# A change to a kernel

A Trainium2 kernel in Tile. Each change is traced through the code before it is run; then its result is given, and at the end why.

## The inputs

From the reference program:

~~~python
D_MODEL = 1024
BATCH = 1
SEQ = 256
DEPTH = 1
RET_HEADS = 4
RET_DK = 128
RET_DV = 256
RET_CHUNK = 128
ROPE_BASE = 10000.0
ATT_PATTERNS = ((128, 1), (512, 4), (2048, 16))
ATT_GROUPS = 3
ATT_HEADS_PER_GROUP = 4
ATT_HEADS = ATT_GROUPS * ATT_HEADS_PER_GROUP
ATT_DH = 128
ATT_QBLOCK = 128
REL_BUCKETS = 32
REL_MAX_EXACT = REL_BUCKETS // 2
REL_MAX_DIST = 2048
N_EXPERTS = 32
TOP_K = 4
D_EXPERT = D_MODEL
SWIGLU_LIMIT = 7.0
SWIGLU_ALPHA = 1.702
MOE_BLOCK = 128
EPS = 1e-6
GN_EPS = 1e-5
RET_QK_W = RET_HEADS * RET_DK
RET_V_W = RET_HEADS * RET_DV
ATT_W = ATT_HEADS * ATT_DH
ATT_OUT_W = ATT_HEADS_PER_GROUP * ATT_DH
IN_SPLITS = (RET_QK_W, RET_QK_W, RET_V_W, RET_V_W, ATT_W, ATT_W, ATT_W, D_MODEL, D_MODEL)
IN_W = 9728
DEPTH_2 = 2
N_MIXERS = 2
HEAD_DIM = 64
N_MIX_HEADS = 12
W_MIX = N_MIX_HEADS * HEAD_DIM
N_MEM_HEADS = 4
W_MEM = N_MEM_HEADS * HEAD_DIM
N_MEM = 256
GMLP_CHUNK = 128
MOBA_BLOCK = 256
MOBA_TOPK = 3
MOBA_Q_BLOCK = 64
LN_EPS = 1e-5
def setup_inputs(seed=0):
    out = dict(first_inputs(seed))
    for name, value in second_inputs(seed + 1).items():
        if name != "x":
            out[name + "_2"] = value
    return out
def setup_inputs(seed=0):
    import zlib
    import numpy as np
    out = dict(_drawn_inputs(seed))
    spreads = {}
    factors = {'g_mix': 4.208,
     'rel_bias': 5.609,
     'g_ffn': 3.565,
     'b_router': 5.51,
     'b_mlp1': 8.0,
     'b_mlp2': 45.157,
     'g_final': 2.715,
     'a_ln_v_g_2': 89.906,
     'a_ln_v_b_2': 91.574,
     'a_b_s_2': 8.948,
     'mem_2': 2.758,
     'w_mem_kv_2': 2.694}
    for name, (base, spread) in spreads.items():
        noise = np.random.default_rng([zlib.crc32(name.encode()), seed]).standard_normal(out[name].shape)
        drawn = base * np.exp(spread * noise) if base else spread * noise
        out[name] = __import__('jax').numpy.asarray(drawn.astype(out[name].dtype))
    for name, factor in factors.items():
        out[name] = (out[name] * factor).astype(out[name].dtype)
    return out
~~~

## The kernel

This version passes the check below. Parts that the changes do not touch are left out, as marked.

~~~python
import math
from contextlib import ExitStack, contextmanager
import numpy as np
import concourse.bass as bass
import concourse.tile as tile
from concourse import mybir
F32 = mybir.dt.float32
F32R = mybir.dt.float32r
I32 = mybir.dt.int32
U32 = mybir.dt.uint32
AF = mybir.ActivationFunctionType
OP = mybir.AluOpType
AX = mybir.AxisListType
PSUM = bass.MemoryType.PSUM
P = 128
T = 256
D = 1024
NEG = -1e30
RMS_EPS = 1e-6
NORM_EPS = 1e-5
ALPHA = 4.0 ** 0.25
DFF = 2816
SLOTS = 64
def _bucket(dist):
    small = dist < 16
    ratio = np.log(np.maximum(dist, 1).astype(np.float32) / np.float32(16)) / np.float32(math.log(128.0))
    large = np.minimum(16 + (ratio * np.float32(16)).astype(np.int32), 31)
    return np.where(small, dist, large)
def constants():
# ... lines 30 to 35 left out
    c["slots"] = np.tile(np.arange(64) + 1, (P, 2))
    c["experts"] = np.tile(np.arange(32), (P, 1))
# ... lines 38 to 79 left out
    def __init__(self):
        self.halves = []
    def __getitem__(self, ix):
        n = self.halves[0].shape[1]
        return self.halves[ix[1] // n][(ix[0], ix[1] % n) + tuple(ix[2:])]
class Weights:
    def __init__(self, tc, raw, nraw):
        self.nc, self.raw, self.nraw = tc.nc, raw, nraw
        self.plan, self.tiles, self.split_tiles, self.loads = [], {}, {}, []
        self.loaded = self.done = self.taken = 0
        self.ahead = 0
        self.parts = None
        self.tc, self.base = tc, None
        self.behind = {}
        self.extra = {}
        self.direct = set()
    @contextmanager
    def urgent(self):
        assert self.base is None
        self.base = self.tc.cur_priority
        with self.tc.high_priority():
            yield
        self.base = None
    def add(self, key, ap, whole=False):
        self.plan.append((key, ap, whole))
    def load_to(self, n):
        first = n - self.nraw
        for i in sorted(self.extra):
            n += first <= i <= n
        while self.loaded < min(n, len(self.plan)):
            ap = self.plan[self.loaded][1]
            k, f = ap.shape[1], ap.shape[2]
            t = self.extra[self.loaded] if self.loaded in self.extra else self.raw.tile([P, 2048], F32, name="raw")
            v = t[:, :k * f].rearrange("p (k f) -> p k f", f=f)
            self.loads.append(self.nc.sync.dma_start(v, ap))
            self.tiles[self.loaded] = v
            self.loaded += 1
    def split_half(self, i, half):
        if i in self.direct:
            self.split_tiles[i] = self.tiles[i], None
            return
        with self.tc.high_priority(offset=0 if self.base is None else self.tc.cur_priority - self.base):
            self.split_now(i, half)
    def split_now(self, i, half):
# ... lines 124 to 126 left out
        hi = self.parts.tile([P, 1024], F32R, name="whi")[:, :k * f].rearrange("p (k f) -> p k f", f=f)
        lo = self.parts.tile([P, 1024], F32R, name="wlo")[:, :k * f].rearrange("p (k f) -> p k f", f=f)
        with ExitStack() as es:
            for o in self.behind.pop((i, half), ()):
                es.enter_context(self.tc.issue_after(o.ins))
            self.nc.scalar.activation(hi, w, AF.Copy)
            self.nc.vector.tensor_tensor(lo, w, hi.bitcast(F32), OP.subtract)
        for p, t in zip(self.split_tiles.setdefault(i, (Part(), Part())), (hi, lo)):
            p.halves.append(t)
    def split_to(self, n):
        i = self.taken
        while n > 0 and i < len(self.plan):
            if not self.plan[i][2]:
                for half in range(2):
                    if n > 0 and 2 * i + half >= self.done:
                        self.load_to(i + self.nraw)
                        self.split_half(i, half)
# ... lines 144 to 149 left out
    def next(self, key):
        assert self.plan[self.taken][0] == key, (self.plan[self.taken][0], key)
        self.taken += 1
        return self.taken - 1
    def take_whole(self, key):
        self.load_to(self.taken + self.nraw)
        return self.tiles.pop(self.next(key))
    def take(self, key):
        self.split_to(self.ahead)
        return self.split_tiles.pop(self.next(key))
def body(tc, A, out, offs, dbg):
    nc = tc.nc
    V, S, PE = nc.vector, nc.scalar, nc.tensor
    ctx = ExitStack()
    ps = ctx.enter_context(tc.tile_pool(name="ps", bufs=4, space=PSUM))
    keep = ctx.enter_context(tc.tile_pool(name="keep", bufs=1))
    raw = ctx.enter_context(tc.tile_pool(name="rawp", bufs=6))
    sm = ctx.enter_context(tc.tile_pool(name="small", bufs=2))
    scratch = ctx.enter_context(tc.tile_pool(name="scratch", bufs=1, space=bass.MemoryType.DRAM))
    def bank(tag):
        return ps.tile([P, 512], F32, name="bank_" + tag, tag=tag)
    W = Weights(tc, raw, 6)
    def kpf(ap, c0, w, k0=0, kn=8):
        return ap[k0 * P:(k0 + kn) * P, c0:c0 + w].rearrange("(k p) f -> p k f", p=P)
    def plan_nat(key, ap, c0, w=512, kt=8):
        for k0 in range(0, kt, 4):
            W.add((key, k0), kpf(ap, c0, w, k0, min(4, kt - k0)), key[0] == "ada")
    w_ada, w_in = A["w_ada"][0], A["w_in"][0]
    ada_late = []
    ada_late += [4, 5, 10, 11, 6, 7, 8, 9]
    stage = []
    def want(kind, *a):
        stage.append((kind,) + a)
        if kind == "nat":
            plan_nat(a[0], a[1], a[2], 512, a[3] if len(a) > 3 else 8)
        elif kind == "sq":
            W.add((a[0], 0), kpf(a[1], a[2], 256))
    def late_ada(n=1):
        for _ in range(n):
            if ada_late:
                j = ada_late.pop(0)
                plan_nat(("ada", j), w_ada, j * 512)
                stage.append(("ada", j))
    for n, js in ((0, (0, 2)), (4, (1, 3))):
        for j in js:
            plan_nat(("ada", j), w_ada, j * 512)
        for q, c0 in (("rq", 0), ("rk", 512)):
            W.add((q, n), kpf(w_in, c0, 512, n, 4))
    for n, c0 in (("rv0", 1024), ("rv1", 1536), ("rg0", 2048), ("rg1", 2560)):
        want("nat", n, w_in, c0)
    for hp in range(2):
        for g in range(3):
            for n, c0 in (("aq", 3072), ("ak", 4608), ("av", 6144)):
                want("sq", (n, g, hp), w_in, c0 + g * 512 + hp * 256)
            if hp == 0 and g:
                late_ada(2)
    for h in range(2):
        want("nat", f"ga{h}", w_in, 7680 + 512 * h)
        want("nat", f"wro{h}", A["w_ret_o"][0], 512 * h)
    late_ada(2)
    for h in range(2):
        want("nat", f"gb{h}", w_in, 8704 + 512 * h)
        want("nat", f"wao{h}", A["w_att_o"][0], 512 * h, 4)
        if h == 0:
# ... lines 214 to 217 left out
    def plan_mem(i, kv):
        for n in kv:
            W.add((("m" + n, i), 0), kpf(A["w_mem_kv_2"][i], 256 * (n == "v"), 256))
    w1, w2 = A["w_mlp1"][0], A["w_mlp2"][0]
    jobs = []
# ... lines 223 to 229 left out
    for kind, e, c in jobs:
        if kind == "c":
            plan_nat((kind, e, c), w1[e], c * 512)
        else:
            for k0 in (4 * c, 4 * c + 2):
                W.add(((kind, e, c), k0), kpf(w2[e], 0, D, k0, 2))
    a_in, b_in = A["a_w_in_2"][0], A["b_w_in_2"][0]
    plan_mem(0, "k")
    plan_nat("av0", a_in, 768)
    plan_mem(0, "v")
    W.add(("av1", 0), kpf(a_in, 1280, 256))
    W.add(("aqm", 0), kpf(a_in, 1536, 256))
    plan_mem(1, "kv")
    plan_nat("au0", a_in, 0)
    W.add(("au1", 0), kpf(a_in, 512, 256))
    ffn_jobs = [("f", 0)] + [j for q in range(1, 10) for j in (("f", q), ("o", q - 1))]
    ffn_jobs[-1:] = [("f", 10), ("o", 8), ("o", 9), ("o", 10)]
    def plan_rest(i):
        for k0 in (0, 4):
            for h in range(2):
                W.add((("mo", i, h), k0), kpf(A["w_mix_out_2"][i], h * 512, 512, k0, 4))
        for kind, j in ffn_jobs:
            if kind == "f":
                W.add((("fg", i, j), 0), kpf(A["w_ffn_in_2"][i], j * 256, 256))
                W.add((("fu", i, j), 0), kpf(A["w_ffn_in_2"][i], DFF + j * 256, 256))
            else:
                W.add((("fo", i, j), 0), kpf(A["w_ffn_out_2"][i], 0, D, 2 * j, 2))
    plan_rest(0)
    for n, j in (("bv", 0), ("bv", 1), ("bqm", 0), ("bq", 0), ("bk", 0), ("bq", 1), ("bk", 1), ("bv", 2), ("bq", 2), ("bk", 2)):
        key = n if n == "bqm" else (n, j)
        W.add((key, 0), kpf(b_in, ("bq", "bk", "bv", "bqm").index(n) * 768 + j * 256, 256))
    plan_rest(1)
    def copy_s(o, i, **kw):
        return S.activation(o, i, AF.Copy, **kw)
    def split(hi, lo, src):
        return copy_s(hi, src), V.tensor_tensor(lo, src, hi.bitcast(F32), OP.subtract)
    def gemm_nat(key, xh, xl, w=512, kt=8, last=False):
        pss = [bank("a") for _ in range(2)]
        n = {0: 0, 1: 0}
        tot = kt * 3
        def mm(tb, xx, wpart):
            PE.matmul(pss[tb][:, :w], xx, wpart, start=n[tb] == 0, stop=n[tb] == tot - 1)
            n[tb] += 1
        def one(tb, k0, hi, lo, ks):
            for k in ks:
                xs = slice(tb * P, tb * P + P)
                mm(tb, xh[:, k0 + k, xs], hi[:, k])
                mm(tb, xh[:, k0 + k, xs], lo[:, k])
                mm(tb, xl[:, k0 + k, xs], hi[:, k])
        if last:
            us = []
            for k0 in range(0, kt, 4):
                us.append((k0, W.take((key, k0))))
                W.ahead = 2
            for tb in range(2):
                for k0, (hi, lo) in us:
                    one(tb, k0, hi, lo, range(4))
        else:
            for k0 in range(0, kt, 4):
                hi, lo = W.take((key, k0))
                for ks in ((0, 1), (2, 3)):
                    for tb in range(2):
                        one(tb, k0, hi, lo, ks)
        return pss
    def gemm_t(key, xh, xl, tag="a"):
        hi, lo = W.take((key, 0))
        b = bank(tag)
        v = b.rearrange("p (a t) -> p a t", t=T)
        for m in range(2):
            ms = slice(m * P, m * P + P)
            for k in range(8):
                PE.matmul(v[:, m], hi[:, k, ms], xh[:, k], start=k == 0, stop=False)
                PE.matmul(v[:, m], hi[:, k, ms], xl[:, k], start=False, stop=False)
                PE.matmul(v[:, m], lo[:, k, ms], xh[:, k], start=False, stop=k == 7)
        return v
    def after(*ops):
        es_ = ExitStack()
        for o in ops:
            es_.enter_context(tc.issue_after(o.ins))
        return es_
    def rows_each(w, v, tb, xh, xl):
        hi, lo = w
        ts = slice(tb * P, tb * P + P)
        for k in range(8):
            PE.matmul(v[:, tb], xh[:, k, ts], hi[:, k], start=k == 0, stop=False)
            PE.matmul(v[:, tb], xh[:, k, ts], lo[:, k], start=False, stop=False)
            PE.matmul(v[:, tb], xl[:, k, ts], hi[:, k], start=False, stop=k == 7)
    def gemm_v(key, xh, xl):
        w = W.take((key, 0))
        v = bank("a").rearrange("p (a t) -> p a t", t=T)
        for tb in range(2):
            rows_each(w, v, tb, xh, xl)
        return v
    def rsqrt(x, scale, eps, n):
        z = sm.tile([P, 16], F32, name="rs_z")[:, :n]
        t = sm.tile([P, 16], F32, name="rs_t")[:, :n]
        y = sm.tile([P, 16], F32, name="rs_y", bufs=4)[:, :n]
        V.tensor_scalar(z, x, scale, eps, OP.mult, OP.add)
        V.tensor_scalar(y.bitcast(I32), z.bitcast(I32), -0.5, float(0x5F1FFFF9), OP.mult, OP.add)
        za = sm.tile([P, 2], F32, name="rs_za")
        for i, (a, b) in enumerate(((0.703952253, 1.68191411), (0.5 * (1 + 3.2e-7), 1.5 * (1 + 3.2e-7)))):
            if n == 1:
                V.tensor_scalar(za[:, i:i + 1], z, -a, None, OP.mult)
                V.scalar_tensor_tensor(t, y, za[:, i:i + 1], y, OP.mult, OP.mult)
            else:
                V.scalar_tensor_tensor(t, y, -a, y, OP.mult, OP.mult)
                V.tensor_tensor(t, t, z, OP.mult)
            V.scalar_tensor_tensor(y, t, b, y, OP.add, OP.mult)
        return y
    cm = keep.tile([P, A["c_main"].shape[1]], F32, name="cm")
    def con(n):
        o, w = offs[n]
        return cm[:, o:o + w]
    ident = con("ident")
    x = keep.tile([P, 2, D], F32, name="x")
    gtf = keep.tile([P, D], F32, name="gtf")
    b1w = keep.tile([P, D], F32, name="b1w", tag="kv0")
    b1r = keep.tile([P, D], F32R, name="b1r", tag="kv1")
    x_rows = A["x"][0].rearrange("(b p) d -> p b d", p=P)
    def dump(name, ap):
        if name in dbg:
            nc.sync.dma_start(dbg[name], ap)
    es = ExitStack()
    pa = ctx.enter_context(tc.tile_pool(name="pa", bufs=1))
    W.parts = ctx.enter_context(tc.tile_pool(name="parts", bufs=6))
    W.ahead = 2
    pda = es.enter_context(tc.tile_pool(name="pda", bufs=1))
    hh = pa.tile([P, 8, T], F32R, name="hh", tag="hh")
    hl = pa.tile([P, 8, T], F32R, name="hl", tag="hl")
    reth = pa.tile([P, 8, T], F32R, name="reth", tag="reth")
    retl = pa.tile([P, 8, T], F32R, name="retl", tag="retl")
    rows = pda.tile([32, P], F32, name="rows", tag="rows")
# ... lines 362 to 365 left out
    b12 = pda.tile([P, 512], F32, name="b12")
# ... lines 367 to 372 left out
    cols = pda.tile([P, 32], F32, name="cols")
    V.tensor_copy(cols, b[:, :32])
    cs = pda.tile([P, 8], F32, name="cs")
# ... lines 376 to 378 left out
    def ada_cols(j, on_pe):
        ev = pda.tile([P, 512], F32, name="ada_ev", bufs=2)
        b = bank("b")
        n = 0
        for k0 in (0, 4):
            w = W.take_whole((("ada", j), k0))
            for k in range(4):
                c = cs[:, k0 + k:k0 + k + 1]
                if k0 + k in on_pe:
                    for q in range(4):
                        PE.matmul(b[:, n * 4 + q:n * 4 + q + 1], w[:, k, q * P:(q + 1) * P], c, start=True, stop=True)
                    n += 1
                elif k0 + k == 0:
                    V.tensor_scalar(ev, w[:, k], c, None, OP.mult)
                else:
                    V.scalar_tensor_tensor(ev, w[:, k], c, ev, OP.mult, OP.add)
        for q in range(4):
            PE.matmul(b[:, n * 4 + q:n * 4 + q + 1], ev[:, q * P:(q + 1) * P], con("ones")[:, :1], start=True, stop=True)
        if not n:
            return b[:, :4]
        r = pda.tile([P, 4], F32, name="ada_r", bufs=2)
        V.reduce_sum(r, b[:, :n * 4 + 4].rearrange("p (n q) -> p q n", q=4), AX.X)
        return r
    def ada_bcast(j, dst):
        ev = pda.tile([P, 512], F32, name="ada_ev", bufs=2)
        V.tensor_scalar(ev, b12, ident[:, j:j + 1], None, OP.mult)
        for k0 in (0, 4):
            w = W.take_whole((("ada", j), k0))
            for k in range(4):
                V.scalar_tensor_tensor(ev, w[:, k], cs[:, k0 + k:k0 + k + 1], ev, OP.mult, OP.add)
        b = bank("b")
        PE.matmul(b, con("ones"), ev, start=True, stop=True)
        copy_s(dst[:, (j % 2) * 512:(j % 2) * 512 + 512], b)
    sh_c = pda.tile([P, 8], F32, name="sh_c")
    sc_c = pda.tile([P, 8], F32, name="sc_c")
    def ada_shift(k0, on_pe):
        ks = slice(k0, k0 + 4)
        V.tensor_tensor(sh_c[:, ks], ada_cols(k0 // 4, on_pe), b_sh[:, ks], OP.add)
    def ada_scale(k0, on_pe):
        ks = slice(k0, k0 + 4)
        V.tensor_tensor(sc_c[:, ks], ada_cols(2 + k0 // 4, on_pe), b_sc[:, ks], OP.add)
        V.tensor_tensor(sc_c[:, ks], sc_c[:, ks], gmix[:, ks], OP.mult)
    ada_shift(0, (3, 7))
    er = ExitStack()
    pr = er.enter_context(tc.tile_pool(name="pr", bufs=1, reuse_waits="tile"))
    rot = pr.tile([P, 2, 2, P], F32, name="rot")
    dec = pr.tile([P, 4, 3, P], F32, name="dec")
    flip = pda.tile([P, P], F32, name="flip", tag="rows")
    ssq = pda.tile([P, 2], F32, name="ssq")
    xn = pa.tile([P, 2, D], F32, name="xn", tag="reth")
    xnT = pa.tile([P, 8, T], F32, name="xnT", tag="retl")
    for tb in range(2):
        S.activation(xn[:, tb], x[:, tb], AF.Square, accum_out=ssq[:, tb:tb + 1])
    rstd = rsqrt(ssq, 1.0 / D, RMS_EPS, 2)
    for tb in range(2):
        S.activation(xn[:, tb], x[:, tb], AF.Copy, scale=rstd[:, tb:tb + 1])
    def transpose_to(src, tag, k0):
        b = bank(tag).rearrange("p (k t) -> p k t", t=T)
        for tb in range(2):
            for k in range(2):
                PE.transpose(b[:, k, tb * P:tb * P + P], src[:, tb, (k0 + k) * P:(k0 + k + 1) * P], ident)
        return b
    for k0 in range(0, 8, 2):
        b = transpose_to(xn, "b", k0)
        copy_s(xnT[:, k0:k0 + 2], b)
    banks = {n: [bank("a") for _ in range(2)] for n in ("rq", "rk")}
    hT = xn.rearrange("p b d -> p (b d)").rearrange("p (k t) -> p k t", t=T)
    for k0 in (0, 4):
        with tc.high_priority():
            if k0:
                ada_shift(k0, ())
            ada_scale(k0, () if k0 else (7,))
            for k in range(k0, k0 + 4):
                last_s = S.activation(hh[:, k], xnT[:, k], AF.Identity, scale=sc_c[:, k:k + 1], bias=sh_c[:, k:k + 1])
                V.tensor_scalar(hT[:, k], xnT[:, k], sc_c[:, k:k + 1], sh_c[:, k:k + 1], OP.mult, OP.add)
                if k % 2:
                    kk = slice(k - 1, k + 1)
                    last_v = V.tensor_tensor(hl[:, kk], hT[:, kk], hh[:, kk].bitcast(F32), OP.subtract)
        if k0:
            with tc.issue_after(W.loads[9].ins):
                nc.sync.dma_start(rot, A["c_rot"])
            with tc.issue_after(W.loads[-1].ins):
                nc.sync.dma_start(dec, A["c_dec"])
                nc.sync.dma_start(flip, A["c_flip"])
                nc.sync.dma_start(b12[:12], A["b_ada"][0].rearrange("(j f) -> j f", f=512))
                nc.sync.dma_start(cm[:, 2 * P:], A["c_main"][:, 2 * P:])
        for n in ("rq", "rk"):
            with ExitStack() as es_:
                es_.enter_context(tc.issue_after(last_v.ins))
                if n == "rk":
                    es_.enter_context(tc.issue_after(last_s.ins))
                hi, lo = W.take((n, k0))
            if n == "rk":
                W.ahead = 2 + 4 * (k0 // 4)
            for ks in ((0, 1), (2, 3)):
                for tb in range(2):
                    ts = slice(tb * P, tb * P + P)
                    for k in ks:
                        PE.matmul(banks[n][tb], hh[:, k0 + k, ts], hi[:, k], start=k0 + k == 0, stop=False)
                        PE.matmul(banks[n][tb], hl[:, k0 + k, ts], hi[:, k], start=False, stop=False)
                    for k in ks:
                        PE.matmul(banks[n][tb], hh[:, k0 + k, ts], lo[:, k], start=False, stop=k0 + k == 7)
    late = {}
    def ada_late_step(j):
        if j == 4:
            late["gta"] = pt.tile([P, D], F32, name="gta")
        if j == 6:
            late["ss"] = pa.tile([P, 2, D], F32, name="ss", tag="reth")
        ada_bcast(j, gtf if j >= 10 else late["gta"] if j < 6 else late["ss"][:, j // 2 - 3])
        if j >= 8 and j < 10:
            hs = slice(j % 2 * 512, j % 2 * 512 + 512)
            g = pt.tile([P, 512], F32, name="gff", tag="aqT" if j == 8 else "akT")
            nc.scalar.dma_start(g, A["g_ffn"][:, hs].to_broadcast([P, 512]))
            s2 = late["ss"][:, 1, hs]
            V.scalar_tensor_tensor(s2, s2, 1.0, g, OP.add, OP.mult)
    cb = pr.tile([35, 512], F32, name="cb", tag="rot_r")[:, :396]
    cb2 = pr.tile([35, 12], F32, name="cb2")
    nc.scalar.dma_start(cb, A["c_bias"])
# ... lines 497 to 500 left out
    fsb = pr.tile([12, 384], F32, name="fsb", tag="rsc", bufs=2)
    copy_s(fsb, fb[:12, :384])
    fdr = scratch.tile([12, 384], F32, name="fdr")
    nc.scalar.dma_start(fdr, fsb)
    qkT = {}
    for n in ("rq", "rk"):
        pss = banks[n]
        qkT[n] = pr.tile([P, 4, T], F32, name=n + "T")
        for tb in range(2):
            pv = pss[tb].rearrange("p (h a d) -> p h a d", h=4, a=2)
            r = pr.tile([P, 512], F32, name="rot_r", tag="rot_r")
            r2 = pr.tile([P, 512], F32, name="rot_r2", tag="rot_r2")
            r2v = r2.rearrange("p (h a d) -> p h a d", h=4, a=2)
            V.tensor_tensor(r.rearrange("p (h d) -> p h d", h=4), pss[tb].rearrange("p (h d) -> p h d", h=4),
                            rot[:, 0, tb][:, None, :].to_broadcast([P, 4, P]), OP.mult)
            for a in range(2):
                V.tensor_tensor(r2v[:, :, a], pv[:, :, 1 - a],
                                rot[:, 1, tb, a * 64:a * 64 + 64][:, None, :].to_broadcast([P, 4, 64]), OP.mult)
            V.tensor_tensor(r, r, r2, OP.add)
            b = bank("b")
            for h in range(4):
                PE.transpose(b[:, h * P:h * P + P], r[:, h * P:h * P + P], ident)
            copy_s(qkT[n][:, :, tb * P:tb * P + P], b.rearrange("p (h t) -> p h t", h=4))
    rv = pa.tile([P, 2, D], F32, name="rv", tag="x1")
    rg = pa.tile([P, 2, D], F32, name="rg", tag="x2")
    for h in range(2):
        pss = gemm_nat(f"rv{h}", hh, hl)
        for tb in range(2):
            copy_s(rv[:, tb, h * 512:h * 512 + 512], pss[tb])
    for h in range(2):
        pss = gemm_nat(f"rg{h}", hh, hl)
        for tb in range(2):
            S.activation(rg[:, tb, h * 512:h * 512 + 512], pss[tb], AF.Silu)
    def ret_heads(hp):
        scs = []
        for h in (2 * hp, 2 * hp + 1):
            b = bank("b")
            PE.matmul(b[:, :T], qkT["rk"][:, h, :P], qkT["rq"][:, h], start=True, stop=True)
            PE.matmul(b[:, T:T + P], qkT["rk"][:, h, P:], qkT["rq"][:, h, P:], start=True, stop=True)
            sc = pr.tile([P, 3, P], F32, name="rsc", tag="rsc", bufs=2)
            V.tensor_tensor(sc.rearrange("p a t -> p (a t)"), b[:, :384],
                            dec[:, h].rearrange("p a t -> p (a t)"), OP.mult)
            scs.append(sc)
        st = pr.tile([P, 4, 6], F32, name="rst", bufs=2)
        mv = pr.tile([P, 4, 2], F32, name="rmv", bufs=2)
        ys = []
        for tb in range(2):
            y = bank("b")
            for a in range(2):
                vs = slice((2 * hp + a) * 256, (2 * hp + a + 1) * 256)
                ya = y[:, a * 256:(a + 1) * 256]
                if tb == 0:
                    PE.matmul(ya, scs[a][:, 0], rv[:, 0, vs], start=True, stop=True)
                else:
                    PE.matmul(ya, scs[a][:, 1], rv[:, 0, vs], start=True, stop=False)
                    PE.matmul(ya, scs[a][:, 2], rv[:, 1, vs], start=False, stop=True)
                V.bn_stats(st[:, tb * 2 + a], ya)
                V.bn_aggr(mv[:, tb * 2 + a], st[:, tb * 2 + a])
            ys.append(y)
        rs = rsqrt(mv[:, :, 1], 1.0, NORM_EPS, 4)
        for tb in range(2):
            for a in range(2):
                i = tb * 2 + a
                vs = slice((2 * hp + a) * 256, (2 * hp + a + 1) * 256)
                V.tensor_scalar(rg[:, tb, vs], rg[:, tb, vs], rs[:, i:i + 1], None, OP.mult)
                V.scalar_tensor_tensor(rg[:, tb, vs], ys[tb][:, a * 256:(a + 1) * 256], mv[:, i, 0:1], rg[:, tb, vs],
# ... lines 567 to 570 left out
    for k0 in range(0, 8, 2):
# ... lines 572 to 575 left out
    pt = ea.enter_context(tc.tile_pool(name="pt", bufs=1, reuse_waits="tile"))
    M = {}
    att = pa.tile([P, 2, 4, T], F32R, name="att", tag="x2")
    atth, attl = att[:, 0], att[:, 1]
    def att_bias(hp):
        mm_ = pa.tile([P, 4, 2, T], F32, name="M", tag="x1")
        M[hp] = mm_[:, :3]
        mf = mm_[:, 3]
        for g in range(3):
            fap = fdr[g * 4 + 2 * hp:g * 4 + 2 * hp + 2]
            nc.scalar.dma_start(mf, bass.AP(tensor=fap.tensor, offset=fap.offset, ap=[[1, P], [384, 2], [1, T]]))
            b = bank("b").rearrange("p (g c) -> p g c", c=T)
            PE.matmul(b, flip, mf, start=True, stop=True)
            copy_s(M[hp][:, g], b)
    s0, s1, vt = {}, {}, {}
    def att_group(g, hp):
        if g == 0:
            att_bias(hp)
            vt[hp] = pt.tile([P, 3, 2, T], F32, name="avt", bufs=1)
            s_ = pt.tile([P, 2304], F32, name="s_", tag="s")
            s0[hp] = s_[:, :768].rearrange("p (a g k) -> p a g k", a=2, g=3)
            s1[hp] = s_[:, 768:].rearrange("p (a g k) -> p a g k", a=2, g=3)
        qT = pt.tile([P, 2, T], F32, name="aqT", bufs=1)
        kT = pt.tile([P, 2, T], F32, name="akT", bufs=1)
        v = gemm_t(("aq", g, hp), hh, hl)
        S.activation(qT, v, AF.Copy, scale=P ** -0.5)
        v = gemm_t(("ak", g, hp), hh, hl)
        copy_s(kT, v)
        for a in range(2):
# ... lines 605 to 608 left out
            V.tensor_tensor(s0[hp][:, a, g], b[:, T:T + P], M[hp][:, g, a, P:], OP.add)
        v = gemm_v(("av", g, hp), hh, hl)
        copy_s(vt[hp][:, g], v)
    def softmax(s):
        nm = sm.tile([P, 1], F32, name="nm", bufs=4)
        l = sm.tile([P, 1], F32, name="lsum", bufs=4)
        V.reduce_max(nm, s, AX.X, negate=True)
        S.activation(s, s, AF.Exp, bias=nm, accum_out=l)
        V.reciprocal(l, l)
        V.tensor_scalar(s, s, l, None, OP.mult)
    def att_softmax(hp):
        for a in range(2):
# ... lines 621 to 623 left out
            for g in range(3):
# ... lines 625 to 628 left out
                eT = pt.tile([P, 384], F32, name="eT", bufs=2)
# ... lines 630 to 635 left out
    def gate(n, h):
        pss = gemm_nat(f"{n}{h}", hh, hl)
        s = pt.tile([P, 2, 512], F32, name="sig", tag="sig")
        for tb in range(2):
            s_ = S.activation(s[:, tb], pss[tb], AF.Sigmoid)
        sig[n, h] = s
        return s_
    for st_ in stage:
# ... lines 644 to 648 left out
        if isinstance(n, tuple):
            if n[0] == "aq":
                att_group(n[1], n[2])
            if n[0] == "av" and n[1] == 2:
                att_softmax(n[2])
        elif n[:2] in ("ga", "gb"):
# ... lines 655 to 663 left out
        elif n[:3] == "wro":
            h = int(n[3])
            if h == 0:
                m1 = pt.tile([P, 2304], F32, name="m1", tag="s")[:, :2048].rearrange("p (b d) -> p b d", b=2)
            pss = gemm_nat(n, reth, retl)
            for tb in range(2):
                V.tensor_tensor(m1[:, tb, h * 512:h * 512 + 512], pss[tb], sig["ga", h][:, tb], OP.mult)
        elif n[:3] == "wao":
            h = int(n[3])
            pss = gemm_nat(n, atth, attl, kt=4)
            hs = slice(h * 512, h * 512 + 512)
            for tb in range(2):
                t = sig["gb", h][:, tb]
                V.tensor_tensor(t, pss[tb], t, OP.mult)
                V.tensor_tensor(m1[:, tb, hs], m1[:, tb, hs], t, OP.add)
        elif n[:2] == "wo":
            h = int(n[2])
            if h == 0:
                for k0 in range(0, 8, 2):
                    b = transpose_to(m1, "b", k0)
                    split(hh[:, k0:k0 + 2], hl[:, k0:k0 + 2], b)
                rt = pt.tile([P, 1536], F32, name="rt", tag="avt")
                h2 = pt.tile([P, 2304], F32, name="h2", tag="s")[:, :2048].rearrange("p (b d) -> p b d", b=2)
                ss2 = rt[:, :4].rearrange("p (b h) -> p b h", b=2)
            W.ahead = 6 - 2 * h
            pss = gemm_nat(n, hh, hl, last=h == 1)
            W.ahead = 6
            wo_t = pt.tile([P, 2, 512], F32, name="wo_t", tag="sig")
            hs = slice(h * 512, h * 512 + 512)
            with tc.high_priority():
                for tb in range(2):
# ... lines 695 to 704 left out
    W.direct = {first_b + i for i in (9,)}
    for i, tag in ((6, "x1"), (7, "x2")):
        W.extra[first_b + i] = pa.tile([P, 2048], F32, name="raw", tag=tag)
    W.load_to(first_b + 6)
    def small(p, *shape):
        n = int(np.prod(shape))
        v = rt[:p, rt_used[0]:rt_used[0] + n]
        rt_used[0] += n
        if len(shape) == 2:
            v = v.rearrange("p (a b) -> p a b", a=shape[0])
        if len(shape) == 3:
            v = v.rearrange("p (a b c) -> p a b c", a=shape[0], b=shape[1])
        return v
# ... lines 718 to 721 left out
    h2h = pa.tile([P, 2, D], F32R, name="h2h", tag="hh")
    h2l = pa.tile([P, 2, D], F32R, name="h2l", tag="hl")
    h2T = pa.tile([P, 8, T], F32, name="h2T", tag="retl")
# ... lines 725 to 733 left out
    with after(late["sq", 1]):
        S.activation(small(P, 1), ss2[:, 0, :1], AF.Exp)
    tss = [slice(0, P), slice(P, T)]
    copied = None
    for tb in range(2):
        rs = rsqrt(ss2[:, tb, 1:], 1.0 / D, ss2[:, tb, :1], 1)
        for h in range(2):
            hs = slice(h * 512, h * 512 + 512)
            scaled = V.scalar_tensor_tensor(h2[:, tb, hs], h2[:, tb, hs], rs, late["ss"][:, 0, hs], OP.mult, OP.add)
            b = bank("b").rearrange("p (k t) -> p k t", k=4)
            for k in range(4):
                PE.transpose(b[:, k], h2[:, tb, (4 * h + k) * P:(4 * h + k + 1) * P], ident)
            c_ = copy_s(h2T[:, 4 * h:4 * h + 4, tss[tb]], b)
            copied = copied if h else c_
        if tb:
            for t_, after_ in ((0, (late["sq", 1], scaled)), (1, (scaled, copied))):
# ... lines 750 to 756 left out
    for tb in range(2):
        Ls.append(bank("b")[:, :32])
        PE.transpose(Ls[tb], lts[:, tss[tb]], ident[:32, :32])
    for tb in range(2):
# ... lines 761 to 770 left out
    G = keep.tile([P, 2, 32], F32, name="G")
    R = keep.tile([P, 2, 32], F32, name="R")
# ... lines 773 to 781 left out
    for tb in range(2):
# ... lines 783 to 785 left out
    over = keep.tile([P, 2, 32], F32, name="over")
    ov_b = keep.tile([P, 8, 2], F32, name="ov_b")
    ov_g = keep.tile([P, 1, 31], F32, name="ov_g")
# ... lines 789 to 793 left out
    novi = keep.tile([1, 1], I32, name="novi")
# ... lines 795 to 798 left out
    for i, tag in ((8, "reth"), (9, "retl")):
        W.extra[first_b + i] = pa.tile([P, 2048], F32, name="raw", tag=tag)
    W.load_to(first_b + 6)
    GT = keep.tile([32, T], F32, name="GT")
    gb_ = bank("b")
    for tb in range(2):
# ... lines 805 to 809 left out
    pe = ee.enter_context(tc.tile_pool(name="pe", bufs=1, reuse_waits="tile"))
    ohs = {0: pe.tile([P, 2, 4, SLOTS], F32R, name="ohg")}
    b2 = pe.tile([P, D], F32, name="b2", tag="y")[:32]
    nc.sync.dma_start(b2, A["b_mlp2"][0])
    selb = {0: pe.tile([P, 2, 2, SLOTS], F32R, name="selb", bufs=2)}
    glu0 = pe.tile([P, 4, SLOTS], F32, name="glu")
    spread = {0: pe.tile([P, 2, 2, P], F32, name="spread")}
    lin0 = pe.tile([P, 4, SLOTS], F32, name="lin", bufs=2)
    us0 = pe.tile([P, 512], F32, name="us", tag="us", bufs=2)
    hg = {i: pe.tile([P, 2, 8, 2, SLOTS], F32R, name=f"hg{i}") for i in range(2)}
    first = {"us": us0, "glu": glu0, "lin": lin0}
    def tile_of(n, *shape):
        return first.pop(n) if n in first else pe.tile([P, *shape], F32, name=n, tag=n, bufs=1 if n == "glu" else 2)
    acc = pa.tile([P, 2, D], F32, name="acc", tag="reth")
    jh = con("halves")
    bsel = con("bsel").rearrange("p (e h q) -> p e h q", e=32, h=2)
    apk2 = pa.tile([P, 2, 8, 2, SLOTS], F32R, name="apk2", tag="retl")
    ys, apk, ebank = {}, {}, {}
    def gather(g, d):
        if d == 0:
            if g:
                ohs[g] = pe.tile([P, 2, 4, SLOTS], F32R, name="ohg")
# ... lines 832 to 834 left out
            for p_ in (2 * g, 2 * g + 1):
                if p_ not in hg:
                    pool, tag = (pa, "x1") if p_ % 3 == 2 else (pe, f"hg{p_ % 3}")
                    hg[p_] = pool.tile([P, 2, 8, 2, SLOTS], F32R, name=f"hg{p_ % 3}", tag=tag)
        b = bank("b").rearrange("p (a e s) -> p a e s", a=2, e=4)
# ... lines 840 to 842 left out
        for pr_ in range(2):
            copy_s(hg[2 * g + pr_][:, :, d].rearrange("p e a s -> p a e s"), b[:, :, 2 * pr_:2 * pr_ + 2])
        return None if d else o_
    with tc.high_priority():
        for d in range(8):
# ... lines 848 to 850 left out
    W.behind = {(W.taken, h): (late["sq", 0], onehot) for h in range(2)}
# ... lines 852 to 854 left out
    def spread_pair(p_):
        od = pe.tile([P, 2, 2, P], F32, name="od", tag="us", bufs=2)
        b = bank("b").rearrange("p (e b t) -> p e b t", e=2, b=2)
        for i in range(2):
            for tb in range(2):
                e = 2 * p_ + i
                V.tensor_scalar(od[:, i, tb], con("slots"), R[:, tb, e:e + 1], G[:, tb, e:e + 1], OP.is_equal,
                                OP.mult)
                PE.transpose(b[:, i, tb], od[:, i, tb], ident)
        if p_ not in spread:
            spread[p_] = pe.tile([P, 2, 2, P], F32, name="spread")
        copy_s(spread[p_], b)
    def chunk(e, c):
        if c == 0:
            if e not in selb:
                selb[e] = pe.tile([P, 2, 2, SLOTS], F32R, name="selb", bufs=2)
            copy_s(selb[e], bsel[:, e, :, :, None].to_broadcast([P, 2, 2, SLOTS]))
        u = bank("a")
        for k0 in (0, 4):
            hi, lo = W.take((("c", e, c), k0))
            for k in range(4):
                st = hg[e // 2][:, e % 2, k0 + k]
                if lo is None:
                    PE.matmul(u, st.bitcast(F32), hi[:, k], start=k0 + k == 0, stop=False)
                    continue
                PE.matmul(u, st, hi[:, k], start=k0 + k == 0, stop=False)
                PE.matmul(u, st, lo[:, k], start=False, stop=False)
        PE.matmul(u, selb[e][:, c // 2], b1r[:, c % 2 * 512:c % 2 * 512 + 512], start=False, stop=True)
        us = tile_of("us", 512)
# ... lines 884 to 899 left out
        k0 = c // 2 * 4
# ... lines 901 to 903 left out
    def second(e, part):
        if part == 0:
            yb[e] = [bank("a") for _ in range(2)]
        for k0 in (4 * part, 4 * part + 2):
            if e == 31 and part:
                W.ahead = 8 - k0
            with after(*(low[e] if e == 31 and k0 else [])):
                hi, lo = W.take((("h", e, part), k0))
            for k in range(2):
                st = apk[e][:, k0 + k]
                for h in range(2):
                    hs = slice(h * 512, h * 512 + 512)
                    PE.matmul(yb[e][h], st, hi[:, k, hs], start=k0 + k == 0, stop=False)
                    PE.matmul(yb[e][h], st, lo[:, k, hs], start=False, stop=k0 + k == 7)
        if part == 0:
            return
        if e % 2 == 0:
            both = pa.tile([P, 2, D], F32, name="y", tag="x2")
            ys[e], ys[e + 1] = both[:, 0], both[:, 1]
        for h in range(2):
            hs = slice(h * 512, h * 512 + 512)
            if e < 28:
                copy_s(ys[e][:, hs], yb[e][h])
            else:
                y_ = V.tensor_tensor(ys[e][:, hs], yb[e][h], gtf[:, hs], OP.mult)
        if e == 31:
# ... lines 930 to 933 left out
        for tb in range(2):
            for q in range(2):
                qs = slice(q * 512, q * 512 + 512)
                b = bank("b")
                if e == 1:
                    PE.matmul(b, GT[:, tb * P:tb * P + P], b2[:, qs], start=True, stop=False)
                for i in range(2):
                    PE.matmul(b, spread[e // 2][:, i, tb], ys[e - 1 + i][:, qs], start=i == 0 and e > 1, stop=i == 1)
                if e == 1:
                    v_ = copy_s(acc[:, tb, qs], b)
                else:
                    to = acc if e < 28 else x
                    v_ = V.tensor_tensor(to[:, tb, qs], b, to[:, tb, qs], OP.add)
        return v_
    def past_slots():
        big = pe.tile([P, 2, 8, P], F32, name="ov_t", tag="hg1")
        h2T, aT = big[:, 0], big[:, 1]
        wt = pe.tile([P, D], F32, name="ov_w", tag="y")
        gl = pe.tile([P, P], F32, name="ov_glu", tag="glu")
        li = pe.tile([P, P], F32, name="ov_lin", tag="lin", bufs=2)
# ... lines 954 to 958 left out
        with tc.If(flag > 0):
            for tb in range(2):
                for k0 in (0, 4):
                    b = bank("b").rearrange("p (k t) -> p k t", t=P)
                    for k in range(4):
                        ks = slice((k0 + k) * P, (k0 + k + 1) * P)
                        PE.matmul(b[:, k], h2h[:, tb, ks].bitcast(F32), ident, start=True, stop=False)
                        PE.matmul(b[:, k], h2l[:, tb, ks].bitcast(F32), ident, start=False, stop=True)
                    copy_s(h2T[:, k0:k0 + 4], b)
                with tc.For_i(0, 32, 1) as e:
# ... lines 969 to 986 left out
                    for h in range(2):
                        hs = slice(h * 512, h * 512 + 512)
                        yo = bank("b")
                        for k0 in range(0, 8, 2):
# ... lines 991 to 997 left out
    def mem_load():
        mem_parts.append(pe.tile([P, 2, D], F32, name="mem", tag="hg1"))
        nc.sync.dma_start(mem_parts[0], A["mem_2"][0].rearrange("(b p) d -> p b d", p=P))
    def mem_t():
        mh = pa.tile([P, 8, T], F32R, name="mem_h", tag="hh")
        ml = pa.tile([P, 8, T], F32R, name="mem_l", tag="hl")
        for k0 in range(0, 8, 2):
            b = transpose_to(mem_parts[0], "b", k0)
            split(mh[:, k0:k0 + 2], ml[:, k0:k0 + 2], b)
        mem_parts[:] = [mh, ml]
    def mem_k(i):
        copy_s(kmT[i], gemm_t(("mk", i), *mem_parts))
    def mem_v(i):
        copy_s(vm[i], gemm_v(("mv", i), *mem_parts))
# ... lines 1012 to 1018 left out
    for kind, e, c in jobs:
# ... lines 1020 to 1024 left out
        if (kind, e, c) in ahead:
            gather(*ahead[kind, e, c])
        with W.urgent() if e == 31 and (kind, c) not in (("c", 0), ("c", 1)) else ExitStack():
            if kind == "c":
                if c == 3 and e % 2 == 0:
                    spread_pair(e // 2)
                chunk(e, c)
            else:
                last_x = second(e, c)
        if (kind, e, c) == ("c", 31, 3):
            last = [n for n, p_ in enumerate(W.plan) if p_[0][0] == ("h", 31, 1)][-1]
            gfin = pa.tile([P, 2048], F32, name="gfin", tag="x1")[:, :D]
# ... lines 1037 to 1041 left out
    def transposed(tb):
        if tb == 0:
            xT["h"] = pa.tile([P, 8, T], F32R, name="xh", tag="reth")
            xT["l"] = pa.tile([P, 8, T], F32R, name="xl", tag="retl")
        ts = slice(tb * P, tb * P + P)
        for k0 in (0, 4):
            b = bank("b").rearrange("p (k t) -> p k t", k=4)
            for k in range(4):
                PE.transpose(b[:, k], x[:, tb, (k0 + k) * P:(k0 + k + 1) * P], ident)
            s_ = copy_s(xT["h"][:, k0:k0 + 4, ts], b)
            v_ = V.tensor_tensor(xT["l"][:, k0:k0 + 4, ts], b, xT["h"][:, k0:k0 + 4, ts].bitcast(F32), OP.subtract)
        return v_, s_
    mem_t()
    kmT, vm = [], []
    for n, to in (("kmT", kmT), ("vm", vm)):
        t = keep.tile([P, 2, 2, T], F32, name=n, tag=f"kv{len(kmT) // 2}")
        to += [t[:, i] for i in range(2)]
    W.ahead = 2
    mem_k(0)
    base = tc.cur_priority
    with tc.high_priority():
        ss3 = sm.tile([P, 2], F32, name="ss3")
        v_ = None
        for tb in range(2):
            sq = pe.tile([P, D], F32, name="sq", tag="y")
            sq_ = S.activation(sq, x[:, tb], AF.Square, accum_out=ss3[:, tb:tb + 1])
        for tb in range(2):
            with after(*([v_] if tb else [])):
                rs = rsqrt(ss3[:, tb:tb + 1], 1.0 / D, RMS_EPS, 1)
                v_ = V.scalar_tensor_tensor(x[:, tb], x[:, tb], rs, gfin, OP.mult, OP.mult)
            t_ = transposed(tb)
            with tc.high_priority(offset=tc.cur_priority - base):
                if tb == 0:
# ... lines 1075 to 1078 left out
                    low_ = t_
                else:
                    with after(v_, low_[1]):
                        W.split_to(4)
    W.ahead = 6
# ... lines 1084 to 1086 left out
    pc = ec.enter_context(tc.tile_pool(name="pc", bufs=1, reuse_waits="tile"))
    em = ExitStack()
    pm = em.enter_context(tc.tile_pool(name="pm0", bufs=1, reuse_waits="tile"))
    def params(g, b, w=D):
        t = pa.tile([P, 2, D], F32, name="lnp", tag="x2")[:, :, :w]
        nc.scalar.dma_start(t[:, 0], g.to_broadcast([P, w]))
        if b is not None:
            nc.scalar.dma_start(t[:, 1], b.to_broadcast([P, w]))
        return t
    ws = pm.tile([P, 12, P], F32, name="ws")
    nc.scalar.dma_start(ws, A["a_w_s_2"][0].rearrange("g t s -> t g s"))
    tri = pc.tile([P, 2, P], F32, name="tri")
    nc.scalar.dma_start(tri, A["c_tri"].rearrange("p (a b) -> p a b", a=2))
    bsr = pm.tile([12, P], F32, name="bsr", tag="gu")
    nc.scalar.dma_start(bsr, A["a_b_s_2"][0])
    bs = pm.tile([P, 12], F32, name="bs")
# ... lines 1103 to 1110 left out
    qz = pa.tile([P, 2, 4, T], F32, name="qz", tag="x1")
# ... lines 1112 to 1114 left out
    junk = pc.tile([P, D], mybir.dt.bfloat16, name="junk")
    def normalize(dst, src, st, n, gb):
        mv = sm.tile([P, 2], F32, name="ln_mv", bufs=2)
        V.bn_aggr(mv, st[:, :n])
        rs = rsqrt(mv[:, 1:2], 1.0, NORM_EPS, 1)
        V.scalar_tensor_tensor(dst, src, mv[:, 0:1], gb[:, 0], OP.subtract, OP.mult)
        V.scalar_tensor_tensor(dst, dst, rs, gb[:, 1], OP.mult, OP.add)
    def add_norm(pss, gb, tb, pool, out_rows=None):
        st = sm.tile([P, 4], F32, name="ln_st", bufs=2)
        xt = x[:, tb]
        for h in range(2):
            hs = slice(h * 512, h * 512 + 512)
            V.scalar_tensor_tensor(xt[:, hs], xt[:, hs], ALPHA, pss[h], OP.mult, OP.add, accum_out=st[:, h:h + 1])
        V.tensor_scalar(st[:, 2:3], st[:, 0:1], st[:, 1:2], -1.0 / D, OP.add, OP.mult)
        S.activation(junk, xt, AF.Square, bias=st[:, 2:3], accum_out=st[:, 3:4])
        ln_y = pool.tile([P, 1536], F32, name="ln_y", tag=f"ex{tb}")[:, :D]
        V.scalar_tensor_tensor(ln_y, xt, st[:, 2:3], gb[:, 0], OP.add, OP.mult)
        rs = rsqrt(st[:, 3:4], 1.0 / D, NORM_EPS, 1)
        for h in range(2):
            hs = slice(h * 512, h * 512 + 512)
            v_ = V.scalar_tensor_tensor(xt[:, hs], ln_y[:, hs], rs, gb[:, 1, hs], OP.mult, OP.add)
            if out_rows is not None:
# ... lines 1137 to 1147 left out
        for tb in range(2):
# ... lines 1149 to 1152 left out
        for tb in range(2):
# ... lines 1154 to 1156 left out
    def heads_in(qt, v):
        for h in range(4):
            r_ = slice(h % 2 * 64, h % 2 * 64 + 64)
            S.activation(qt[r_, h], v[r_, h // 2], AF.Copy, scale=0.125)
    def pair_mem(pm, i, pair, qt, mh, ml):
        et = pm.tile([P, 1536], F32, name="exps", tag=f"ex{pair}")
        ex = et[:, :1024].rearrange("p (b a t) -> p b a t", b=2, a=2)
        with tc.high_priority():
            for tb in range(2):
# ... lines 1166 to 1168 left out
                nm = sm.tile([P, 2], F32, name="nm2", bufs=4)
                l = sm.tile([P, 2], F32, name="l2", bufs=4)
# ... lines 1171 to 1191 left out
    def pair_moba(pm, j, pair, qt, kt, vt_, mh, ml):
        causal2 = tri[:, 1:].to_broadcast([P, 2, P])
        et = pm.tile([P, 1536], F32, name="exps", tag=f"ex{pair}")
        ex = et[:, :1024].rearrange("p (b a t) -> p b a t", b=2, a=2)
        with tc.high_priority():
# ... lines 1197 to 1203 left out
            nm = sm.tile([P, 4], F32, name="nm4", bufs=4)
            l = sm.tile([P, 4], F32, name="l4", bufs=4)
# ... lines 1206 to 1229 left out
    def mix_out(i, mh, ml):
        pss = [[bank("a") for _ in range(2)] for _ in range(2)]
        def some(tb, h, w, k0, ks):
            ts = slice(tb * P, tb * P + P)
            for k in ks:
                PE.matmul(pss[tb][h], mh[:, k0 + k, ts], w[0][:, k], start=k0 + k == 0, stop=False)
                PE.matmul(pss[tb][h], mh[:, k0 + k, ts], w[1][:, k], start=False, stop=False)
                PE.matmul(pss[tb][h], ml[:, k0 + k, ts], w[0][:, k], start=False, stop=k0 + k == 7)
# ... lines 1238 to 1246 left out
        for tb in range(2):
# ... lines 1248 to 1250 left out
    def mix_tiles():
        return [pa.tile([P, 8, T], F32R, name="mix" + n, tag="h" + n) for n in "hl"]
    def gmlp():
        gb = params(A["a_ln_v_g_2"], A["a_ln_v_b_2"], 768)
        v = pm.tile([P, 1536], F32, name="gv").rearrange("p (b d) -> p b d", b=2)
        u = pm.tile([P, 2, 768], F32, name="gu", tag="gu")
        st = pc.tile([P, 2, 2, 6], F32, name="gst")
        pss = gemm_nat("av0", xT["h"], xT["l"])
        for tb in range(2):
# ... lines 1260 to 1263 left out
        for tb in range(2):
# ... lines 1265 to 1274 left out
        def gated(g0s):
            for g0 in g0s:
                b = bank("b").rearrange("p (g c d) -> p g c d", g=4, c=2)
                for g in range(4):
                    gs = slice((g0 + g) * 64, (g0 + g + 1) * 64)
                    PE.matmul(b[:, g], ws[:, g0 + g], v[:, :, gs], start=True, stop=True)
                    V.scalar_tensor_tensor(u[:, :, gs], b[:, g], bs[:, g0 + g:g0 + g + 1], u[:, :, gs], OP.add, OP.mult)
                k0 = g0 // 2
                b = transpose_to(u, "b", k0)
                split(mh[:, k0:k0 + 2], ml[:, k0:k0 + 2], b)
        pss = gemm_nat("au0", xT["h"], xT["l"])
        for tb in range(2):
# ... lines 1287 to 1293 left out
    def ffn(pf, i, gu):
# ... lines 1295 to 1297 left out
        for kind, j in ffn_jobs:
            if kind == "f":
                g = gu[0] if j == 0 else gemm_t(("fg", i, j), xT["h"], xT["l"], "b")
                sg = pf.tile([P, 2, T], F32, name="sg", bufs=2)
# ... lines 1302 to 1306 left out
                ah = pf.tile([P, 2, T], F32R, name="ah", bufs=3)
                al = pf.tile([P, 2, T], F32R, name="al", bufs=3)
# ... lines 1309 to 1329 left out
    for i in range(2):
        if i == 0:
            mh, ml = gmlp()
        else:
            mh, ml = mix_tiles()
            pm = em.enter_context(tc.tile_pool(name="pm1", bufs=1, reuse_waits="tile"))
            vts = []
            for j in range(3):
                vts.append(pm.tile([P, 2, T], F32, name="bvt", bufs=3))
# ... lines 1339 to 1343 left out
            for j in range(3):
# ... lines 1345 to 1348 left out
                kt = pm.tile([P, 2, T], F32, name="bkT", bufs=2)
# ... lines 1350 to 1363 left out
        pf = ef.enter_context(tc.tile_pool(name="pf", bufs=1, reuse_waits="tile"))
# ... lines 1365 to 1375 left out
NAMES = ("x", "c", "w_ada", "b_ada", "g_mix", "w_in", "rel_bias", "w_ret_o", "w_att_o", "w_o", "g_ffn", "w_router",
# ... lines 1377 to 1379 left out
def kernel(**inputs):
# ... lines 1381 to 1386 left out
    aps = {n[3:]: nc.dram_tensor(n, a.shape, mybir.dt.from_np(a.dtype), kind="ExternalInput").ap()
           for n, a in arrays.items()}
    out = nc.dram_tensor("out_0", (1, T, D), F32, kind="ExternalOutput").ap()
# ... lines 1390 to 1394 left out
~~~

## The check

Each version is built for the chip and then run in the instruction-level simulator with its race detector on. The run must end, and the outputs must be finite and agree with the reference within bounds. A version can fail by a data race, a semaphore race, a deadlock, NaN or inf, wrong values, a read of memory that it has not written, or a refusal by the build. The simulator fills memory that was never written with NaN and refuses most reads of bytes that still belong to an earlier tile. Tile gives a tile its slot at its first write; tiles of one tag take their slots in the order in which the code first writes them, while other ready work may be reordered; a deadlock over slots is found when the kernel is built.

## Change 1, to the kernel above

~~~diff
--- before.py
+++ after.py
@@ -192,10 +192,13 @@
                 stage.append(("ada", j))
     for n, js in ((0, (0, 2)), (4, (1, 3))):
         for j in js:
+            if j == 3:
+                W.add(("rv0", 0), kpf(w_in, 1024, 512, 0, 4))
             plan_nat(("ada", j), w_ada, j * 512)
         for q, c0 in (("rq", 0), ("rk", 512)):
             W.add((q, n), kpf(w_in, c0, 512, n, 4))
-    for n, c0 in (("rv0", 1024), ("rv1", 1536), ("rg0", 2048), ("rg1", 2560)):
+    W.add(("rv0", 4), kpf(w_in, 1024, 512, 4, 4))
+    for n, c0 in (("rv1", 1536), ("rg0", 2048), ("rg1", 2560)):
         want("nat", n, w_in, c0)
     for hp in range(2):
         for g in range(3):
@@ -443,11 +446,22 @@
         copy_s(xnT[:, k0:k0 + 2], b)
     banks = {n: [bank("a") for _ in range(2)] for n in ("rq", "rk")}
     hT = xn.rearrange("p b d -> p (b d)").rearrange("p (k t) -> p k t", t=T)
+    def rv0_mm(k0, hi, lo):
+        if k0 == 0:
+            banks["rv0"] = [bank("b") for _ in range(2)]
+        for ks in ((0, 1), (2, 3)):
+            for tb in range(2):
+                ts = slice(tb * P, tb * P + P)
+                for k in ks:
+                    PE.matmul(banks["rv0"][tb], hh[:, k0 + k, ts], hi[:, k], start=k0 + k == 0, stop=False)
+                    PE.matmul(banks["rv0"][tb], hl[:, k0 + k, ts], hi[:, k], start=False, stop=False)
+                    PE.matmul(banks["rv0"][tb], hh[:, k0 + k, ts], lo[:, k], start=False, stop=k0 + k == 7)
     for k0 in (0, 4):
         with tc.high_priority():
             if k0:
-                ada_shift(k0, ())
-            ada_scale(k0, () if k0 else (7,))
+                ada_shift(k0, (3, 7))
+                rv0_w = W.take(("rv0", 0))
+            ada_scale(k0, (3, 6, 7) if k0 else (7,))
             for k in range(k0, k0 + 4):
                 last_s = S.activation(hh[:, k], xnT[:, k], AF.Identity, scale=sc_c[:, k:k + 1], bias=sh_c[:, k:k + 1])
                 V.tensor_scalar(hT[:, k], xnT[:, k], sc_c[:, k:k + 1], sh_c[:, k:k + 1], OP.mult, OP.add)
@@ -462,6 +476,8 @@
                 nc.sync.dma_start(flip, A["c_flip"])
                 nc.sync.dma_start(b12[:12], A["b_ada"][0].rearrange("(j f) -> j f", f=512))
                 nc.sync.dma_start(cm[:, 2 * P:], A["c_main"][:, 2 * P:])
+        if k0:
+            rv0_mm(0, *rv0_w)
         for n in ("rq", "rk"):
             with ExitStack() as es_:
                 es_.enter_context(tc.issue_after(last_v.ins))
@@ -478,6 +494,7 @@
                         PE.matmul(banks[n][tb], hl[:, k0 + k, ts], hi[:, k], start=False, stop=False)
                     for k in ks:
                         PE.matmul(banks[n][tb], hh[:, k0 + k, ts], lo[:, k], start=False, stop=k0 + k == 7)
+    rv0_mm(4, *W.take(("rv0", 4)))
     late = {}
     def ada_late_step(j):
         if j == 4:
@@ -524,7 +541,7 @@
     rv = pa.tile([P, 2, D], F32, name="rv", tag="x1")
     rg = pa.tile([P, 2, D], F32, name="rg", tag="x2")
     for h in range(2):
-        pss = gemm_nat(f"rv{h}", hh, hl)
+        pss = gemm_nat(f"rv{h}", hh, hl) if h else banks["rv0"]
         for tb in range(2):
             copy_s(rv[:, tb, h * 512:h * 512 + 512], pss[tb])
     for h in range(2):
~~~

### Trace

1. The hunks in order.
   - Plan: `("rv0", 0)` goes in ahead of ada 3 and `("rv0", 4)` after the n = 4 pair. `want("nat", "rv0", ...)` goes away, so `stage` loses that entry too.
   - New `rv0_mm`: two banks of tag "b", 24 matmuls per bank over its two calls.
   - k0 = 4 block: `ada_shift(k0, (3, 7))`, then `W.take(("rv0", 0))`, then `ada_scale` with `(3, 6, 7)`. These touch the raw, whi and wlo slots, bank "b" and `ada_r`.
   - `rv0_mm(0, ...)` comes before the rq/rk matmuls of k0 = 4.
   - `rv0_mm(4, ...)` comes after the loop.
   - `pss` for h = 0 becomes `banks["rv0"]`.

2. Does the order of takes still match the plan, given the assertion in `next`?
   - Plan indices: 0,1 ada0; 2,3 ada2; 4 rq0; 5 rk0; 6,7 ada1; 8 rv0/0; 9,10 ada3; 11 rq4; 12 rk4; 13 rv0/4; 14,15 rv1.
   - Takes: `ada_shift(0)` takes 0,1 and `ada_scale(0)` takes 2,3. The rq/rk loop takes 4,5 and `ada_shift(4)` takes 6,7. Then come rv0/0 at 8, `ada_scale(4)` at 9,10, rq4 and rk4 at 11,12, rv0/4 at 13, and `gemm_nat("rv1")` at 14,15.
   - Keys and order agree. The slices `kpf(w_in, 1024, 512, 0, 4)` and `(…, 4, 4)` are exactly what `plan_nat` produced for rv0. The total entry count is unchanged, so later indices do not shift.

3. `stage` loses rv0. The printed branches act on tuples, "ga"/"gb", "wro", "wao" and "wo". Lines 644 to 648 and 655 to 663 are left out, but rv0's multiplication was issued by the explicit loop over h, which the diff redirects. Nothing printed needs the missing entry.

4. Raw slots, six of them, counted in turn: load i + 6 is taken to need tile i released.
   - The take at 8 has `W.ahead` = 2, set by `2 + 4 * (0 // 4)` in the first trip. It calls `load_to(14)`; load 13 needs tile 7, which ada1 read earlier in the code.
   - The take at 10 calls `load_to(16)`; load 15 needs tile 9, used just before.
   - The take at 13 has ahead 6 and reaches i = 15 with `load_to(21)`; load 20 needs tile 14, split just before.
   - The end of `split_to` is left out; these counts are taken from its printed `n > 0` and `done` tests and its `load_to(i + self.nraw)` call.
   - No load needs a reader that comes later in the code, so no cycle arises here.

5. Do the DMA edges still make sense? `W.loads[9]` is now the first half of ada3 rather than the second. At that line 16 loads exist, so the index is valid, and `W.loads[-1]` is load 15. The rot, dec, flip, b12 and cm transfers follow those loads on the sync queue. Counted so, load 15 waits for tile 9, whose readers are the earlier ada3 operations; they read `con("ones")` only in its already-loaded place, as `ada_shift(0)` does. No ada operation reads rot, dec or b12 before its write: `b12` is read only in `ada_bcast`, later.

6. Parts slots, six per tag, two per weight, also counted in turn: rq0 takes 0,1; rk0 2,3; rv0/0 4,5; rq4 reuses 0,1 after rq0's matmuls; rk4 reuses 2,3; rv0/4 reuses 4,5 after `rv0_mm(0)`; rv1/0 and rv1/4 reuse the slots of rq4 and rk4.
   - The question is whether a holder waits on a later holder. rv0/0 is held across ada3, but its consumer `rv0_mm(0)` comes before the takes of rq4 and needs only `hh`, `hl` for k 0 to 3 plus two banks.
   - The splits of rq4 carry `issue_after(last_v)`. `last_v` depends on ada3 and hT, not on rv0's matmuls.
   - High priority can pull the rv0/0 split forward, yet same-tag first writes keep code order, and the rk0 split ahead of it waits on its load and on the k0 = 0 `last_s` and `last_v`. No loop closes.

7. The extended `on_pe` sets. For `(3, 6, 7)` in `ada_cols`, the matmuls at k = 3, 6, 7 write columns 0-3, 4-7 and 8-11, and the final ev product writes 12-15. `reduce_sum` reads `n * 4 + 4` = 16 columns as 4 groups. For `(3, 7)` it is 12 columns.
   - k = 0 is not in the set, so `ev` is initialised by `tensor_scalar`.
   - Each column has one `start=True, stop=True` matmul. The Trainium skill's PSUM page says `first_mm` clears bits and not data, so earlier columns survive.
   - The sum still covers all eight k tiles once. Operands are F32 from SBUF; `ada_r` [P, 4] has two slots, and its earlier users are read at once.

8. Bank "b", four slots. Order of first writes: ada2, ada1, ada3, rv0 twice, then the fb bank, then four rotation transposes. The banks before rv0 are each emptied by an evacuation written earlier.
   - Can holding two for rv0 starve the rotation? Two slots remain for fb and the rotation banks; each of the latter is emptied by its own `copy_s` directly after its transposes.
   - If a slot were awaited by rotation in turn instead, the rv0 banks are freed by `copy_s(rv[:, tb, :512], pss[tb])`. That needs only the rv0 matmuls and tile `rv` in tag x1, and not the rotation results. The scheduler may issue it as ready work.
   - Bank "a": rq and rk hold four, and rv1's two wait for the rq rotation reads, which do not depend on rv1. In the old code rv0 waited there the same way, so demand on "a" is lower now.

9. Accumulation in `rv0_mm`. For tb = 0 the first matmul is k = 0 with start true; every later one has start false, so k 1 to 3 add. The second call begins at k0 + k = 4 with no start and continues onto the same bank. The last is k = 7 on `lo`, with stop.
   - Between calls, rq4 and rk4 write tag "a" banks, so no foreign `first_mm` clears rv0's bits; each tile has a whole 2 KiB bank of 512 fp32.
   - The three products hh·hi, hl·hi, hh·lo match `gemm_nat`'s set.
   - `Part.__getitem__` maps k 0 to 3 onto two halves of two each, correct for a 512-wide weight.

10. Reads of `hh` and `hl`: the first call uses k 0 to 3, written in the first trip; the second uses 4 to 7, written in the high-priority part of the second trip. `hh` is not written again until the wo stage. The consumer for h = 0 writes `rv[:, tb, 0:512]`, with h = 1 unchanged, so `ret_heads` (partly left out) gets the same tensor.

11. Space: no SBUF tag or slot is added, and PSUM stays at four plus four banks.

12. Weighing: the riskiest new access is the pair of "b" banks kept open from `rv0_mm(0)` through the rotation. It is closed by the two remaining slots and by `copy_s(rv…)` depending only on rv0's own matmuls. No fault was found, so the forecast is that it passes. The remaining doubt lies in scheduling around the high-priority take.

Verdict before the run: it passes the check (chance of passing: 88 in 100).

### Result

The version passed the check.

## Why change 1 passed

A near version read memory that it had not written, or went out of bounds:

~~~text
RuntimeError: Attempt to read data for sbuf tensor ada_ev_186 (id: 38) accessed memory that's uninitialized
~~~

From that version to this one:

~~~diff
--- before.py
+++ after.py
@@ -191,12 +191,9 @@
                 plan_nat(("ada", j), w_ada, j * 512)
                 stage.append(("ada", j))
-    early = 3
     for n, js in ((0, (0, 2)), (4, (1, 3))):
         for j in js:
-            if early == j:
+            if j == 3:
                 W.add(("rv0", 0), kpf(w_in, 1024, 512, 0, 4))
             plan_nat(("ada", j), w_ada, j * 512)
-        if n and early == 4:
-            W.add(("rv0", 0), kpf(w_in, 1024, 512, 0, 4))
         for q, c0 in (("rq", 0), ("rk", 512)):
             W.add((q, n), kpf(w_in, c0, 512, n, 4))
@@ -425,5 +422,5 @@
         V.tensor_tensor(sc_c[:, ks], ada_cols(2 + k0 // 4, on_pe), b_sc[:, ks], OP.add)
         V.tensor_tensor(sc_c[:, ks], sc_c[:, ks], gmix[:, ks], OP.mult)
-    ada_shift(0, ())
+    ada_shift(0, (3, 7))
     er = ExitStack()
     pr = er.enter_context(tc.tile_pool(name="pr", bufs=1, reuse_waits="tile"))
@@ -450,11 +447,7 @@
     banks = {n: [bank("a") for _ in range(2)] for n in ("rq", "rk")}
     hT = xn.rearrange("p b d -> p (b d)").rearrange("p (k t) -> p k t", t=T)
-    early_w = {}
-    def rv0_mm(k0):
+    def rv0_mm(k0, hi, lo):
         if k0 == 0:
             banks["rv0"] = [bank("b") for _ in range(2)]
-            hi, lo = early_w[0]
-        else:
-            hi, lo = W.take(("rv0", k0))
         for ks in ((0, 1), (2, 3)):
             for tb in range(2):
@@ -467,10 +460,7 @@
         with tc.high_priority():
             if k0:
-                if early == 1:
-                    early_w[0] = W.take(("rv0", 0))
                 ada_shift(k0, (3, 7))
-                if early == 3:
-                    early_w[0] = W.take(("rv0", 0))
-            ada_scale(k0, (3, 6, 7) if k0 else (0,))
+                rv0_w = W.take(("rv0", 0))
+            ada_scale(k0, (3, 6, 7) if k0 else (7,))
             for k in range(k0, k0 + 4):
                 last_s = S.activation(hh[:, k], xnT[:, k], AF.Identity, scale=sc_c[:, k:k + 1], bias=sh_c[:, k:k + 1])
@@ -488,7 +478,5 @@
                 nc.sync.dma_start(cm[:, 2 * P:], A["c_main"][:, 2 * P:])
         if k0:
-            if early == 4:
-                early_w[0] = W.take(("rv0", 0))
-            rv0_mm(0)
+            rv0_mm(0, *rv0_w)
         for n in ("rq", "rk"):
             with ExitStack() as es_:
@@ -507,5 +495,5 @@
                     for k in ks:
                         PE.matmul(banks[n][tb], hh[:, k0 + k, ts], lo[:, k], start=False, stop=k0 + k == 7)
-    rv0_mm(4)
+    rv0_mm(4, *W.take(("rv0", 4)))
     late = {}
     def ada_late_step(j):
~~~

The change gives more of the `ada_cols` products to the PE, and that is where it could most easily break. `ev` gets its first bytes from one branch only: `elif k0 + k == 0:` with `V.tensor_scalar(ev, w[:, k], c, None, OP.mult)`. Every later k outside `on_pe` reads `ev` as the addend of `V.scalar_tensor_tensor`. The test `if k0 + k in on_pe` comes first, so a set holding 0 skips that write.

The passing sets, `(3, 7)`, `(3, 6, 7)` and `(7,)`, all leave out 0.

The near version called `ada_scale` with `(0,)` in its first trip. There k = 1 read a tile that nothing had written, which is the message's uninitialized `ada_ev_186`. Every other `on_pe` set of that version, `()`, `(3, 7)` and `(3, 6, 7)`, omits 0, so this call is the cause. The code decides the rule, and the message confirms it.

The early rv0 product also holds. Its plan indices 8 and 13 match the order of takes. Its two "b" banks stay open through rq and rk, which use "a", and `copy_s(rv...)` frees them.

On a chip. No chip run of this version is shown, and a pass in the simulator leaves that open.

The trace in hindsight. The forecast was right. Step 7 decided it: "k = 0 is not in the set, so `ev` is initialised by `tensor_scalar`", which is exactly the line the near version bypassed. Recounted: 24 matmuls per rv0 bank, rv0 at plan indices 8 and 13, 16 loads at the edges, and 12 and 16 columns in `ada_cols`.

Steps 4 and 6 rest partly on the left-out parts of `split_to` and `split_now`. Step 8 takes the tag of the fb bank, and step 5 the place of `con("ones")`, from left-out lines. The pass settles the doubt over scheduling around the high-priority take for this build.

To carry over. When terms of a sum move to another engine through an index set, check that the term whose branch initialises the accumulator stays out of the set, for every call and every trip.
